# A change to a kernel

A Trainium2 kernel in Tile. Each change is traced through the code before it is run; then its result is given, and at the end why.

## The reference

~~~python
import numpy as np
def setup_inputs():
    B, N = 8, 2176
    return {
        "a": np.random.randn(B, N, N).astype(np.float32),
        "b": np.random.randn(B, N, N).astype(np.float32),
    }
def reference(a, b):
    prod = np.matmul(a, b)
    traces = np.diagonal(prod, axis1=1, axis2=2).sum(axis=-1)
    return traces.astype(np.float32)
import numpy as _np_drawn
_drawn = setup_inputs
def setup_inputs():
    _np_drawn.random.seed(228853995)
    return _drawn()
~~~

## The kernel

This version passes the check below.

~~~python
from contextlib import ExitStack
import concourse.bass as bass
import concourse.tile as tile
from concourse import mybir
from concourse.ordered_engine_set import OrderedEngineSet
from concourse._compat import with_exitstack
class Counted:
    def __init__(self, nc, name):
        self.sem, self.count = nc.alloc_semaphore(name), 0
    def by(self, ins, n=1):
        ins.then_inc(self.sem, n)
        self.count += n
        return self.count
@with_exitstack
def kernel_body(
    ctx: ExitStack,
    tc: tile.TileContext,
    a: bass.AP,
    b: bass.AP,
    out: bass.AP,
):
    nc = tc.nc
    P = 128
    BATCH, N, N2 = a.shape
    assert N == N2 and N % P == 0
    NT = N // P
    SIX, FIVE = 6, 5
    TWICE = 2 * SIX
    assert TWICE + FIVE == NT
    LAST = BATCH - 1
    FIRST = 2
    bf16 = mybir.dt.bfloat16
    f32 = mybir.dt.float32
    MUL, ADD = mybir.AluOpType.mult, mybir.AluOpType.add
    SLOTS = 3
    ON_TENSOR, CLOSE = 4, 6
    SHARE = N - ON_TENSOR * P
    def sbuf(name, shape, dtype):
        return nc.alloc_sbuf_tensor(name, shape, dtype).ap()
    def psum(name, shape):
        return nc.alloc_psum_tensor(name, shape, f32).ap()
    at = sbuf("at", [P, NT, N], bf16)
    a_six = sbuf("a_six", [P, TWICE, N], bf16)
    rows_b = sbuf("rows_b", [P, NT, N], bf16)
    five, b_six = rows_b[:, 0:FIVE, :], rows_b[:, FIVE:, :]
    identity32 = sbuf("identity32", [P, P], f32)
    identity16 = sbuf("identity16", [P, P], bf16)
    ones = sbuf("ones", [P, 1], f32)
    sums = sbuf("sums", [P, 2, BATCH], f32)
    columns = sbuf("columns", [P, BATCH + 2], f32)
    late = sbuf("late", [P, 8], f32)
    diagonal = sbuf("diagonal", [P, P], bf16)
    result = sbuf("result", [P, BATCH], f32)
    slots = [psum(f"aT{k}", [P, 8, P]) for k in range(SLOTS)]
    trace_ps = psum("trace", [P, 4 * P])[:, 0:P]
    total = psum("total", [P, 4 * P])[0:1, 0:BATCH]
    groups = [(0, SIX, FIVE), (SIX * P, SIX, FIVE + SIX), (TWICE * P, FIVE, 0)]
    def tiles_of(rows, start, m):
        words = rows.bitcast(f32)
        dst = at[:, :, start:start + P * m].rearrange("q v (p r) -> q v p r", r=m)
        pairs, singles = [], []
        for first, bm, v in groups:
            if bm % 2 == 0:
                for t in range(bm // 2):
                    pairs.append((v + 2 * t, first // 2 + t, bm // 2))
            else:
                singles += [(v + r, first + r, bm) for r in range(bm)]
        for v, c0, step in pairs:
            yield (
                [(f32, r, words[:, r, c0:c0 + step * (P - 1) + 1:step]) for r in range(m)],
                dst[:, v:v + 2, :, :],
                lambda ps: ps[:, 0:m, :].bitcast(bf16).rearrange("q r (p s) -> q s p r", s=2),
            )
        each = 16 // m
        for at0 in range(0, len(singles), each):
            some = singles[at0:at0 + each]
            yield (
                [
                    (bf16, n * m + r, rows[:, r, c0:c0 + step * (P - 1) + 1:step])
                    for n, (_, c0, step) in enumerate(some) for r in range(m)
                ],
                dst[:, some[0][0]:some[0][0] + len(some), :, :],
                lambda ps, k=len(some): ps.bitcast(bf16).rearrange("q a b -> q (a b)")[
                    :, 0:k * m * P
                ].rearrange("q (n r p) -> q n p r", r=m, p=P),
            )
    six_tiles = [
        t for g in range(2)
        for t in tiles_of(a_six[:, g * SIX:(g + 1) * SIX, :], g * SIX * P, SIX)
    ]
    five_tiles = list(tiles_of(five, TWICE * P, FIVE))
    tiles = five_tiles + six_tiles
    EACH, HEAD = len(tiles), len(five_tiles)
    NECK = HEAD + len(six_tiles) // 2
    on_vector = [n for n in range(EACH) if n % 4 == 3]
    on_scalar = [n for n in range(EACH) if n not in on_vector]
    assert HEAD - 1 in on_vector and on_scalar[-1] == EACH - 1
    UPTO_HEAD = 1 + on_vector.index(HEAD - 1)
    def flat(t):
        return t.rearrange("p r k -> p (r k)")
    def six(src):
        return src[0:TWICE * P, :].rearrange("(g p r) k -> p g (r k)", g=2, r=SIX)
    def rows_of(src, start, m, r0, r1):
        return src[start:start + P * m, :].rearrange("(p r) k -> p (r k)", r=m)[:, r0 * N:r1 * N]
    by_twos = "p (g r) k -> p g (r k)"
    class Piece:
        def __init__(self, v0, v1, lo=0, hi=N):
            self.v0, self.v1, self.lo, self.hi = v0, v1, lo, hi
            start, m, base = next(g for g in groups if g[2] <= v0 < g[2] + g[1])
            r0, r1 = v0 - base, v1 - base
            assert r1 <= m and (v1 - v0 == 1 or (lo, hi) == (0, N))
            self.dst = flat(rows_b[:, v0:v1, :])[:, lo:hi + (v1 - v0 - 1) * N]
            src = b[LAST, start:start + P * m, :].rearrange("(p r) k -> p (r k)", r=m)
            self.src = src[:, r0 * N + lo:(r1 - 1) * N + hi]
    END = NT - 1
    pieces = [
        Piece(0, 5), Piece(5, 9), Piece(9, 11), Piece(11, 13), Piece(13, 14), Piece(14, 15),
        Piece(15, 16), Piece(END, NT, 6 * P, N), Piece(END, NT, 2 * P, 6 * P), Piece(END, NT, 0, 2 * P),
    ]
    whole = [piece for piece in pieces if piece.v1 < NT]
    long, middle, short = pieces[len(whole):]
    def counted(name):
        return Counted(nc, name)
    def semaphore(name):
        return nc.alloc_semaphore(name)
    d_a6, d_a5, d_b6, d_b5 = (counted(f"load_{x}") for x in ("a6", "a5", "b6", "b5"))
    d_a12, d_row = counted("load_a12"), counted("load_row")
    d_late = [counted(f"late{n}") for n in range(len(pieces))]
    zeros, ready, rounded = counted("zeros"), counted("ready"), counted("rounded")
    moved, clear = semaphore("moved"), semaphore("clear")
    for_scalar, for_vector = semaphore("for_scalar"), semaphore("for_vector")
    free = [semaphore(f"free{k}") for k in range(SLOTS)]
    uses = [len(range(k, EACH, SLOTS)) for k in range(SLOTS)]
    landed = semaphore("landed")
    scalar_done, vector_done = counted("scalar_done"), counted("vector_done")
    product, added = counted("product"), counted("added")
    parts, summed, resulted = counted("parts"), counted("summed"), counted("resulted")
    joined = counted("joined")
    stored = counted("stored")
    gp, act, sp, dve, pe = nc.gpsimd, nc.scalar, nc.sync, nc.vector, nc.tensor
    words = flat(b_six[:, 0:2 * FIRST, :].bitcast(f32))
    def fetch(count, dst, src):
        count.by(gp.dma_start(out=dst, in_=src), 16)
    for r, issuer in enumerate((act, sp)):
        load = issuer.dma_start(
            out=words[:, r * N:(r + 1) * N], in_=rows_of(a[0], TWICE * P, FIVE, r, r + 1),
        )
        tc.no_tile_sem_insts.add(load.ins.name)
        d_row.by(load, 16)
    tc.close()
    tc.compile()
    fetch(d_a5, flat(five[:, FIRST:, :]), rows_of(a[0], TWICE * P, FIVE, FIRST, FIVE))
    fetch(d_a6, a_six.rearrange(by_twos, g=2), six(a[0]))
    for k in range(SLOTS):
        sp.sem_inc(free[k], 1 + uses[k])
    sp.sem_inc(clear)
    for n in range(BATCH):
        sp.wait_ge(d_a5.sem, 16 * (n + 1))
        if n == 0:
            sp.wait_ge(rounded.sem, 1)
        sp.sem_inc(moved)
        sp.wait_ge(d_a6.sem, 16 * (n + 1))
        sp.sem_inc(moved)
        if n == LAST:
            sp.wait_ge(d_a12.sem, 16)
        sp.sem_inc(moved)
    for k, piece in enumerate(whole):
        sp.wait_ge(d_late[k].sem, 16)
        sp.sem_inc(landed, piece.v1 - piece.v0)
    for n in range(BATCH):
        if n == 0:
            gp.wait_ge(zeros.sem, 2)
            for t in (identity32, identity16):
                ready.by(gp.affine_select(
                    out=t, in_=t, compare_op=mybir.AluOpType.not_equal, fill=1.0, base=0,
                    pattern=[[-1, P]], channel_multiplier=1,
                ))
        else:
            gp.wait_ge(product.sem, 2 * n - 1)
            fetch(d_a5, flat(five), rows_of(a[n], TWICE * P, FIVE, 0, FIVE))
            gp.wait_ge(scalar_done.sem, n)
            if n < LAST:
                fetch(d_a6, a_six.rearrange(by_twos, g=2), six(a[n]))
            else:
                for g, load in enumerate((d_a6, d_a12)):
                    fetch(
                        load, flat(a_six[:, g * SIX:(g + 1) * SIX, :]),
                        rows_of(a[n], g * SIX * P, SIX, 0, SIX),
                    )
        gp.wait_ge(for_vector, len(on_vector) * n + UPTO_HEAD)
        if n < LAST:
            fetch(d_b5, flat(five), rows_of(b[n], TWICE * P, FIVE, 0, FIVE))
            if n:
                gp.wait_ge(product.sem, 2 * n)
            fetch(d_b6, b_six.rearrange(by_twos, g=2), six(b[n]))
            continue
        for k, piece in enumerate(pieces):
            if k == 1:
                gp.wait_ge(product.sem, 2 * n)
            fetch(d_late[k], piece.dst, piece.src)
    upto = len(whole)
    gp.wait_ge(parts.sem, upto + 1)
    joined.by(gp.tensor_tensor(
        out=sums[:, 0, LAST:], in0=late[:, upto - 1:upto], in1=late[:, upto:upto + 1], op=ADD,
    ))
    gp.wait_ge(joined.sem, 1)
    gp.wait_ge(parts.sem, upto + 2)
    joined.by(gp.tensor_tensor(
        out=columns[:, 0:BATCH], in0=sums[:, 0, :], in1=sums[:, 1, :], op=ADD,
    ))
    act.wait_ge(d_row.sem, 16 * FIRST)
    rounded.by(act.copy(out=flat(five[:, 0:FIRST, :]), in_=words))
    with nc.Fori(0, BATCH, engines=OrderedEngineSet([act.engine])):
        act.wait_ge(clear, 1).then_inc(clear, -1)
        for k, t in enumerate(on_scalar):
            _, dst, view = tiles[t]
            act.wait_ge(for_scalar, 1 + k)
            ins = act.copy(out=dst, in_=view(slots[t % SLOTS]))
            ins.then_inc(free[t % SLOTS] if t != on_scalar[-1] else scalar_done.sem, 1)
        act.wait_ge(for_scalar, len(on_scalar)).then_inc(for_scalar, -len(on_scalar))
    ready.by(dve.memset(ones, 1.0))
    for t in (identity32, identity16):
        zeros.by(dve.memset(t, 0.0))
    zeros.by(dve.memset(diagonal, 0.0))
    dve.memset(sums, 0.0)
    def multiply_reduce(x, y, acc, out=None):
        return dve.tensor_tensor_reduce(
            out=x if out is None else out, in0=x, in1=y, scale=1.0, scalar=0.0,
            op0=MUL, op1=ADD, accum_out=acc,
        )
    once = nc.alloc_register(dve.engine, "once")
    dve.reg_mov(once, 1)
    with nc.Fori(
        0, dve.snap(once, min_val=1, max_val=BATCH), engines=OrderedEngineSet([dve.engine]),
        hint_back_edge=True,
    ):
        for n in range(BATCH):
            for k, t in enumerate(on_vector):
                _, dst, view = tiles[t]
                if k == 0 and n:
                    dve.wait_ge(product.sem, 2 * n).then_inc(clear, 1)
                dve.wait_ge(for_vector, len(on_vector) * n + k + 1)
                ins = dve.tensor_copy(out=dst, in_=view(slots[t % SLOTS]))
                if t != on_vector[-1]:
                    ins.then_inc(free[t % SLOTS], 1)
                else:
                    vector_done.by(ins)
            dve.wait_ge(vector_done.sem, n + 1).then_inc(free[on_vector[-1] % SLOTS], 1)
            dve.wait_ge(scalar_done.sem, n + 1).then_inc(free[on_scalar[-1] % SLOTS], 1)
            if n == LAST:
                continue
            for k, (load, t, v0) in enumerate(((d_b5, five, 0), (d_b6, b_six, FIVE))):
                dve.wait_ge(load.sem, 16 * (n + 1))
                product.by(multiply_reduce(
                    flat(at[:, v0:v0 + t.shape[1], :]), flat(t), sums[:, k, n:n + 1],
                ))
        for k, piece in enumerate(pieces):
            if piece is middle:
                continue
            if piece is whole[-1]:
                dve.wait_ge(parts.sem, k)
                parts.by(dve.reduce_sum(
                    out=late[:, k + 1:k + 2], in_=late[:, 0:k], axis=mybir.AxisListType.X,
                ))
            if piece in whole:
                acc = late[:, k:k + 1]
            else:
                acc = sums[:, 1, LAST:] if piece is long else columns[:, BATCH:BATCH + 1]
            end = piece.hi if piece is short else N - CLOSE * P if piece is long else SHARE
            dve.wait_ge(d_late[k].sem, 16)
            x, y = (t[:, piece.v0:piece.v1, piece.lo:end] for t in (at, rows_b))
            parts.by(multiply_reduce(x, y, acc))
        dve.wait_ge(added.sem, 1)
        parts.by(multiply_reduce(identity32, trace_ps, columns[:, BATCH + 1:], out=diagonal))
        dve.wait_ge(summed.sem, 1)
        resulted.by(dve.tensor_copy(out=result[:1, :], in_=total))
    alone = OrderedEngineSet([pe.engine])
    with nc.Fori(0, 2, engines=alone) as turn:
        fork = nc.cur_bb
        pe.br_eq(turn, 1, on_true="close", on_false="stream")
        with nc.body("close", valid_engines=alone):
            last = on_scalar[-1] % SLOTS
            pe.wait_ge(free[last], 1 + uses[last])
            pe.matmul(trace_ps, diagonal, diagonal, start=True, stop=False)
            x, y = flat(at), flat(rows_b)
            with nc.Fori(SHARE, SHARE + END * N, N, engines=alone) as first:
                pe.wait_ge(landed, 1).then_inc(landed, -1)
                for c in range(ON_TENSOR):
                    block = bass.ds(first + c * P, P)
                    pe.matmul(trace_ps, x[:, block], y[:, block], start=False, stop=False)
            for k, piece in enumerate(pieces):
                if piece in (long, middle):
                    pe.wait_ge(d_late[k].sem, 16)
                    for c in range(N - CLOSE * P if piece is long else piece.lo, piece.hi, P):
                        block = slice(END * N + c, END * N + c + P)
                        ins = pe.matmul(
                            trace_ps, x[:, block], y[:, block],
                            start=False, stop=piece is middle and c + P == piece.hi,
                        )
            added.by(ins)
            pe.br("meet")
        with nc.body("stream", valid_engines=alone):
            pe.wait_ge(ready.sem, 3)
            with nc.Fori(0, BATCH, engines=alone, hint_back_edge=True):
                for n, (moves, _, _) in enumerate(tiles):
                    use, k = divmod(n, SLOTS)
                    ps = slots[k]
                    if n == 0:
                        pe.wait_ge(moved, 1)
                    if use:
                        pe.wait_ge(free[k], 1 + use)
                    else:
                        pe.wait_ge(free[k], 1 + uses[k]).then_inc(free[k], -uses[k])
                    if n == HEAD:
                        pe.wait_ge(moved, 2)
                    elif n == NECK:
                        pe.wait_ge(moved, 3).then_inc(moved, -3)
                    for dtype, place, src in moves:
                        if dtype == f32:
                            last = pe.transpose(ps[:, place, :], src, identity32)
                        else:
                            ps16 = ps.bitcast(bf16).rearrange("q a b -> q (a b)")
                            last = pe.transpose(ps16[:, place * P:(place + 1) * P], src, identity16)
                    last.then_inc(for_vector if n in on_vector else for_scalar, 1)
            pe.br("meet")
        nc.switch_bb("meet", parent=fork)
    pe.wait_ge(joined.sem, 2)
    pe.matmul(total, ones, columns[:, 0:BATCH], start=True, stop=False)
    for k in range(2):
        pe.wait_ge(parts.sem, len(whole) + 3 + k)
        ins = pe.matmul(
            total[:, LAST:], ones, columns[:, BATCH + k:BATCH + k + 1], start=False, stop=k == 1,
        )
    summed.by(ins)
    sp.wait_ge(resulted.sem, 1)
    stored.by(sp.dma_start(
        out=out.rearrange("(a b) -> a b", a=1), in_=result[:1, :],
    ), 16)
    sp.wait_ge(stored.sem, 16)
_INS = ['a', 'b']
_OUTS = [((8,), 'float32')]
def kernel(**inputs):
    import numpy as _np
    import concourse.bacc as _bacc
    import concourse.tile as _tile
    from concourse import mybir as _mybir
    from concourse.bass_utils import run_bass_kernel_spmd as _run
    nc = _bacc.Bacc("TRN2", target_bir_lowering=False, num_devices=1)
    arrays, args = {}, []
    for name in _INS:
        a = _np.ascontiguousarray(inputs[name])
        if a.dtype.kind in "iu":
            a = a.astype(_np.int64)
        arrays[f"in_{name}_dram"] = a
        args.append(nc.dram_tensor(f"in_{name}_dram", a.shape, _mybir.dt.from_np(a.dtype), kind="ExternalInput").ap())
    for i, (shape, dtype) in enumerate(_OUTS):
        dt = _mybir.dt.from_np(_np.dtype(dtype))
        args.append(nc.dram_tensor(f"out_{i}_dram", shape, dt, kind="ExternalOutput").ap())
    with _tile.TileContext(nc) as tc:
        kernel_body(tc, *args)
    r = _run(nc, [arrays], core_ids=[0])
    got = tuple(r.results[0][f"out_{i}_dram"] for i in range(len(_OUTS)))
    return got[0]
~~~

## The check

Each version is built for the chip and then run in the instruction-level simulator with its race detector on. The run must end, and the outputs must be finite and agree with the reference within bounds. A version can fail by a data race, a semaphore race, a deadlock, NaN or inf, wrong values, a read of memory that it has not written, or a refusal by the build. The simulator fills memory that was never written with NaN and refuses most reads of bytes that still belong to an earlier tile. Tile gives a tile its slot at its first write; tiles of one tag take their slots in the order in which the code first writes them, while other ready work may be reordered; a deadlock over slots is found when the kernel is built.

## Change 1, to the kernel above

~~~diff
--- before.py
+++ after.py
@@ -136,7 +136,8 @@
     product, added = counted("product"), counted("added")
     parts, summed, resulted = counted("parts"), counted("summed"), counted("resulted")
     joined = counted("joined")
-    stored = counted("stored")
+    stored, near = counted("stored"), counted("near")
+    SPAN = 11 * P
     gp, act, sp, dve, pe = nc.gpsimd, nc.scalar, nc.sync, nc.vector, nc.tensor
     words = flat(b_six[:, 0:2 * FIRST, :].bitcast(f32))
     def fetch(count, dst, src):
@@ -218,6 +219,8 @@
             ins = act.copy(out=dst, in_=view(slots[t % SLOTS]))
             ins.then_inc(free[t % SLOTS] if t != on_scalar[-1] else scalar_done.sem, 1)
         act.wait_ge(for_scalar, len(on_scalar)).then_inc(for_scalar, -len(on_scalar))
+    act.wait_ge(d_late[len(whole) - 1].sem, 16)
+    near.by(act.copy(out=a_six[:, 1, 0:SPAN], in_=a_six[:, 0, 0:SPAN]))
     ready.by(dve.memset(ones, 1.0))
     for t in (identity32, identity16):
         zeros.by(dve.memset(t, 0.0))
@@ -288,16 +291,7 @@
                 for c in range(ON_TENSOR):
                     block = bass.ds(first + c * P, P)
                     pe.matmul(trace_ps, x[:, block], y[:, block], start=False, stop=False)
-            for k, piece in enumerate(pieces):
-                if piece in (long, middle):
-                    pe.wait_ge(d_late[k].sem, 16)
-                    for c in range(N - CLOSE * P if piece is long else piece.lo, piece.hi, P):
-                        block = slice(END * N + c, END * N + c + P)
-                        ins = pe.matmul(
-                            trace_ps, x[:, block], y[:, block],
-                            start=False, stop=piece is middle and c + P == piece.hi,
-                        )
-            added.by(ins)
+            pe.wait_ge(near.sem, 1)
             pe.br("meet")
         with nc.body("stream", valid_engines=alone):
             pe.wait_ge(ready.sem, 3)
@@ -324,6 +318,16 @@
                     last.then_inc(for_vector if n in on_vector else for_scalar, 1)
             pe.br("meet")
         nc.switch_bb("meet", parent=fork)
+    for k, piece in enumerate(pieces):
+        if piece in (long, middle):
+            pe.wait_ge(d_late[k].sem, 16)
+            for c in range(N - CLOSE * P if piece is long else piece.lo, piece.hi, P):
+                block = slice(END * N + c, END * N + c + P)
+                ins = pe.matmul(
+                    trace_ps, x[:, block], y[:, block],
+                    start=False, stop=piece is middle and c + P == piece.hi,
+                )
+    added.by(ins)
     pe.wait_ge(joined.sem, 2)
     pe.matmul(total, ones, columns[:, 0:BATCH], start=True, stop=False)
     for k in range(2):
~~~

### Trace

1. Hunks in order.
- Hunk 1: new counted semaphore `near`; constant `SPAN = 11 * P` = 1408.
- Hunk 2: ScalarE, after its `Fori`, waits on `d_late[len(whole) - 1]` at 16, then copies `a_six[:, 0, 0:SPAN]` to `a_six[:, 1, 0:SPAN]` (bf16, SBUF) and increments `near`.
- Hunk 3: the matmuls of `long` and `middle` into `trace_ps`, their `d_late[k]` waits and `added.by(ins)` leave the body "close"; `pe.wait_ge(near.sem, 1)` takes their place before `pe.br("meet")`.
- Hunk 4: the same block is placed after `nc.switch_bb("meet", parent=fork)`, before `pe.wait_ge(joined.sem, 2)`.

2. Numbers. NT = 17, END = 16, SHARE = 2176 − 512 = 1664. `whole` holds the pieces with `v1 < 17`: indices 0 to 6, so the new wait is on `d_late[6]`, `Piece(15, 16)`. `long`, `middle`, `short` are indices 7, 8, 9. Tile counts: `pairs` has 3 + 3 = 6 entries, `singles` 5. For m = 6, `each` = 2 gives 3 single tiles, 9 per group, 18 in all. For m = 5, `each` = 3 gives 2, so 8. EACH = 26, HEAD = 8, NECK = 17. `on_vector` = 3, 7, 11, 15, 19, 23, UPTO_HEAD = 2; `on_scalar` has 20 entries ending at 25, slot 1. `uses` = 9, 9, 8. Both asserts hold: 7 is in `on_vector`, 25 is last.

3. Operands of the new copy. Both are `[128, 1408]` bf16 slices of `a_six` in SBUF, unit step, offsets 0 and 2176 elements, within a row of 2176. The ranges 0..1407 and 2176..3583 are disjoint. ScalarE already copies SBUF to SBUF in `rounded.by(act.copy(...))`, there with a cast. No new memory is allocated. Row 0 is written for the last batch by `fetch(load, flat(a_six[:, g * SIX:(g + 1) * SIX, :]), ...)` with g = 0 on `d_a6`, so the bytes read are written data.

4. Is the read of row 0 ordered after that DMA? SyncE does `sp.wait_ge(d_a6.sem, 16 * (n + 1))`, 128 for n = 7, then the second `sp.sem_inc(moved)` of that batch. TensorE waits `pe.wait_ge(moved, 2)` at tile 8 and `moved` at 3 at tile 17 of trip 7. Tile 25 of that trip increments `for_scalar` to 20, and ScalarE's copy for k = 19 waits `act.wait_ge(for_scalar, 1 + k)`. The new copy stands behind that wait in ScalarE's stream. The chain DMA, SyncE, TensorE, ScalarE is complete.

5. Is the write of row 1 ordered after TensorE's transposes that read row 1? Those belong to group 0, tiles 8 to 16, through `words[:, r, ...]` and `rows[:, r, ...]` with r = 1. Each tile's last transpose carries `last.then_inc(...)`. ScalarE has waited on `for_scalar` reaching 20, raised by the last transpose of tile 25. The Trainium skill, "TensorE: Matmul & The Clock Gate", states that matmuls start and finish in program order, and that a transpose is a matmul. Tiles 11 and 15, which signal VectorE instead, therefore finished before tile 25 did. A second chain agrees: the g = 0 tiles on ScalarE were each waited on directly. No later instruction reads or writes `a_six`: GpSimd's last `a_six` fetches are those of n = 7, covered by `moved` at 3 (`sp.wait_ge(d_a12.sem, 16)`). Overwriting row 1 changes no value that reaches the output.

6. Neighbours on ScalarE. The previous copy writes `at` and reads `slots[1]`; the new one touches only `a_six`. No byte is shared, so no same-engine hazard arises. The closing `act.wait_ge(for_scalar, len(on_scalar)).then_inc(for_scalar, -len(on_scalar))` stays inside the loop, unchanged.

7. The wait on `d_late[6]`. One DMA increments it, `fetch(d_late[k], piece.dst, piece.src)`, by 16, and nothing decrements it. SyncE and VectorE also wait at 16; a third waiter at the full count can be met by that one DMA only. Can it come? GpSimd issues it after `for_vector` ≥ 6·7 + 2 = 44 and `product.sem` ≥ 14, neither dependent on `near`. `near` has one increment and one wait at 1.

8. Control flow on TensorE. Turn 0: `br_eq(turn, 1, ...)` goes to "stream", which ends in `pe.br("meet")`. Turn 1 goes to "close", then "meet". Does the moved block run on both turns? If it did, `added` would reach 2 and turn 0 would accumulate into `trace_ps` before its `start=True` matmul. In the diff the added `for k, piece in enumerate(pieces):` has four spaces, level with `pe.wait_ge(joined.sem, 2)`, while `nc.switch_bb(...)` has eight. The block is outside `with nc.Fori(0, 2, ...)` and is emitted where the `total` matmuls are, after the loop. It runs once; `added.count` is 1, matching `dve.wait_ge(added.sem, 1)`.

9. Waits that went with the removed block: `pe.wait_ge(d_late[k].sem, 16)` for k = 7 and 8. Both reappear in hunk 4. The waits that guard `at` and `diagonal` stay in "close": `pe.wait_ge(free[last], 1 + uses[last])`, `free[1]` at 10, raised by VectorE after `scalar_done` ≥ 8 and `vector_done` ≥ 8. This precedes the moved matmuls in TensorE's stream.

10. Names in the moved block. `x, y = flat(at), flat(rows_b)` are assigned in "close" and remain Python locals; the "stream" body assigns `ps`, `use`, `k`, `last`, `dtype`, `place`, `src`, not `x` or `y`. The slices are static and use no loop register. `long`: c from 2176 − 768 = 1408 to 2048, six blocks, inside its loaded range 768..2176. `middle`: c = 256, 384, 512, 640, four blocks, `stop` at 640 + 128 = 768. VectorE covers 768..1408 and 0..256, so row 16 is covered once.

11. Accumulation group. `start=True` on the `diagonal` matmul, 16 × 4 blocks in the `landed` loop, ten moved blocks, all in program order with no other matmul between them: after "close" come only the `near` wait, the branch and the loop exit. `total` is a separate `[P, 4 * P]` fp32 tensor of 2 KiB, its `start=True` matmul follows the `stop`. VectorE reads `trace_ps` after `added`, which is attached to the last matmul itself.

12. Deadlock through the new wait? TensorE waits on `near`; ScalarE needs its loop finished (`clear` from VectorE at n = 7, `for_scalar` from "stream", which TensorE finished in turn 0) and `d_late[6]`. The `landed` loop has already consumed 5 + 4 + 2 + 2 + 1 + 1 + 1 = 16 increments, the last after `d_late[6]`. Downstream, `joined` at 2 needs `parts` ≥ 9: six pieces, the `reduce_sum`, piece 6, `long`, none waiting on `added`. No cycle closes.

13. Weighing. No certain fault was found. The riskiest new access is ScalarE's write to `a_six[:, 1, 0:SPAN]` against TensorE's reads in tiles 8 to 13, closed by `act.wait_ge(for_scalar, 1 + k)` at 20 with in-order matmul completion. Next is the placement of the moved block, closed by its indentation outside the loop. The copy is only a delay and the arithmetic is unchanged, so the version is expected to pass.

Verdict before the run: it passes the check (chance of passing: 88 in 100).

### Result

The version passed the check. It also gave the right result on a Trainium2 chip.

## Why change 1 passed

A near version failed with a semaphore race:

~~~text
SemaphoreRace: PE (I-516) waits for semaphore $113 late7 >= 12, which can be met part-way through Pool (I-219) (incremented it to 16): on hardware the wait may pass before all of it has landed.
~~~

From that version to this one:

~~~diff
--- before.py
+++ after.py
@@ -137,5 +137,6 @@
     parts, summed, resulted = counted("parts"), counted("summed"), counted("resulted")
     joined = counted("joined")
-    stored = counted("stored")
+    stored, near = counted("stored"), counted("near")
+    SPAN = 11 * P
     gp, act, sp, dve, pe = nc.gpsimd, nc.scalar, nc.sync, nc.vector, nc.tensor
     words = flat(b_six[:, 0:2 * FIRST, :].bitcast(f32))
@@ -219,4 +220,6 @@
             ins.then_inc(free[t % SLOTS] if t != on_scalar[-1] else scalar_done.sem, 1)
         act.wait_ge(for_scalar, len(on_scalar)).then_inc(for_scalar, -len(on_scalar))
+    act.wait_ge(d_late[len(whole) - 1].sem, 16)
+    near.by(act.copy(out=a_six[:, 1, 0:SPAN], in_=a_six[:, 0, 0:SPAN]))
     ready.by(dve.memset(ones, 1.0))
     for t in (identity32, identity16):
@@ -276,5 +279,4 @@
         resulted.by(dve.tensor_copy(out=result[:1, :], in_=total))
     alone = OrderedEngineSet([pe.engine])
-    MOSTLY = 12
     with nc.Fori(0, 2, engines=alone) as turn:
         fork = nc.cur_bb
@@ -290,5 +292,5 @@
                     block = bass.ds(first + c * P, P)
                     pe.matmul(trace_ps, x[:, block], y[:, block], start=False, stop=False)
-            pe.wait_ge(d_late[len(whole)].sem, MOSTLY)
+            pe.wait_ge(near.sem, 1)
             pe.br("meet")
         with nc.body("stream", valid_engines=alone):
~~~

The change moves the `long` and `middle` matmuls out of "close" and puts a pacing wait where they stood. That wait is the weak point. Here it is `pe.wait_ge(near.sem, 1)`, and `near` has one increment, attached to the new `act.copy`. That copy waits for `d_late[6]` at the full 16.

The near version paced TensorE with `pe.wait_ge(d_late[len(whole)].sem, MOSTLY)`. `len(whole)` is 7 and `MOSTLY` is 12, which is the message's "late7 >= 12", raised by the one `fetch` of 16 for `long`. The message gives the deciding rule: a wait that can be met part-way through a DMA's increment is a race. The Trainium skill, "DMA: Bandwidth & Descriptors", agrees: up to 16 engines each add 1, and only 16 means that all data landed. `pe.wait_ge(d_late[k].sem, 16)` on the same semaphore stands in both versions and is safe because it asks for the full count. It also precedes the reads of `long`, so the wait at 12 likely guarded no data; chip behaviour there was not run.

The other risk is the copy's write to `a_six[:, 1, 0:SPAN]`, which tiles 8 to 13 read. `act.wait_ge(for_scalar, 1 + k)` at 20 follows tile 25's last transpose, and TensorE finishes matmuls in program order.

The trace in hindsight. Steps 5 and 7 decided it: the write to row 1 is closed by `for_scalar` at 20, and the new waits ask for a full count, 16 on `d_late[6]` and 1 on `near`. One chain in step 5 is true but partial: "the g = 0 tiles on ScalarE were each waited on directly" covers 7 of the 9 tiles, since 11 and 15 signal `for_vector`. In-order completion closes those, and so do TensorE's waits on `free[k]` at tiles 14 and 18, which need VectorE's copies of tiles 11 and 15. Step 8 inferred from indentation that the moved block is emitted after the loop; the pass and the right result on the chip settle that it ran once.

To carry over. When a wait is added only to pace an engine near the end of a DMA, check that it asks for the DMA's full 16 or for an increment attached to an engine instruction. If a dummy copy supplies that increment, check that its destination has no reader left unordered.
